# A change to a kernel

A Trainium2 kernel in Tile. Each change is traced through the code before it is run; then its result is given, and at the end why.

## The inputs

From the reference program:

~~~python
D_MODEL = 1024
BATCH = 1
SEQ = 1024
DEPTH = 1
DEC_BATCH = 1
DEC_SEQ = 1024
PAST_LEN = 128
GRID_W = 64
GLA_HEADS = 4
GLA_DK = 64
GLA_DV = 128
GLA_KEY = GLA_HEADS * GLA_DK
GLA_VAL = GLA_HEADS * GLA_DV
GLA_RANK = 16
GLA_TAU = 16.0
GLA_CHUNK = 64
POOL_GROUPS = 4
POOL_GC = 64
POOL_WIDTH = POOL_GROUPS * POOL_GC
POOL_WINDOWS = (2, 4, 8, 16)
NA_HEADS = 4
NA_HD = 64
NA_WIDTH = NA_HEADS * NA_HD
NA_WIN_R = 8
NA_WIN_C = 16
N_BRANCH = 3
D_FF = -(-8 * D_MODEL // (3 * 256)) * 256
DEEPNORM_ALPHA = (2 * DEPTH) ** 0.25
DEEPNORM_BETA = (8 * DEPTH) ** -0.25
LN_EPS = 1e-5
RMS_EPS = 1e-6
IN_SIZES = (GLA_KEY, GLA_KEY, GLA_VAL, GLA_VAL, 2 * GLA_RANK, POOL_WIDTH, 3 * NA_WIDTH, N_BRANCH * D_MODEL)
D_IN = sum(IN_SIZES)
IN_OFFSETS = [int(v) for v in np.cumsum(IN_SIZES)[:-1]]
kernel_name = 'hybrid_gla_pool_natten_encoder'
_first_inputs = setup_inputs
_narrow_inputs = setup_inputs
~~~

The reference program's inputs, by name, type and shape:

~~~text
x_prompt: float32 [1, 1024, 1024]
x_sample: float32 [1, 1024, 1024]
w_in: float32 [1, 1024, 5664]
gla_up_f: float32 [1, 16, 256]
gla_up_b: float32 [1, 16, 256]
gla_bias_f: float32 [1, 256]
gla_bias_b: float32 [1, 256]
gla_norm: float32 [1, 128]
pool_w: float32 [1, 4, 64, 64]
pool_scale: float32 [1, 256]
na_rpb: float32 [1, 4, 15, 31]
w_br_a: float32 [1, 512, 1024]
w_br_b: float32 [1, 256, 1024]
w_br_c: float32 [1, 256, 1024]
w_out: float32 [1, 1024, 1024]
ln1_g: float32 [1, 1024]
ln1_b: float32 [1, 1024]
w_gate: float32 [1, 1024, 2816]
w_up: float32 [1, 1024, 2816]
w_down: float32 [1, 2816, 1024]
ln2_g: float32 [1, 1024]
ln2_b: float32 [1, 1024]
~~~

## The kernel

This version passes the check below. Parts that the changes do not touch are left out, as marked.

~~~python
from collections import deque
import numpy as np
import concourse.bass as bass
import concourse.tile as tile
from concourse import mybir
F32 = mybir.dt.float32
F32R = mybir.dt.float32r
U32 = mybir.dt.uint32
AF = mybir.ActivationFunctionType
ALU = mybir.AluOpType
PSUM = bass.MemoryType.PSUM
DRAM = bass.MemoryType.DRAM
T = 1024
D = 1024
NK = 8
DFF = 2816
NF = DFF // 128
ALPHA = 2.0 ** 0.25
LN_EPS = 1e-5
# ... lines 20 to 29 stand in the diff
class Side:
    def __init__(self):
        self.q = deque()
        self.credit = 0.0
        self.rate = 0.0
    def attach(self, steps, over_us):
        self.q.extend(steps)
        self.rate = len(self.q) / max(over_us, 1e-6)
        self.credit = 0.0
    def tick(self, us):
        self.credit += us * self.rate
        while self.credit >= 1.0 and self.q:
            self.credit -= 1.0
            self.q.popleft()()
    def drain(self):
        while self.q:
            self.q.popleft()()
# ... lines 47 to 57 stand in the diff
    def bank(self, tag="m"):
# ... lines 59 to 106 stand in the diff
            j = 0
            c0 = c0 % 512
        else:
            i, j = k // u["per"], k % u["per"]
        return u["hi"][i][:, j, c0:c0 + n], u["lo"][i][:, j, c0:c0 + n]
    def chunk(self, us, fn, units=(), ahead=AHEAD):
        self.chunks.append(dict(us=us, fn=fn, units=list(units), ahead=ahead))
    def hook(self, fn):
        self.chunk(0.0, fn)
    def run(self):
        order = []
        t = 0.0
        seen = set()
        for c in self.chunks:
            c["t"] = t
# ... lines 122 to 131 stand in the diff
            c["fn"]()
# ... lines 133 to 145 stand in the diff
    def const_gla(self):
        nc, ins, ct, q = self.nc, self.ins, self.ct, self.nc.sync
        self.up = ct([128, 4, 128], "up", F32R)
        raw = self.page("upr")
        raw3 = raw.rearrange("p (h c) -> p h c", h=4)
        nc.vector.memset(raw, 0.0)
        self.zb = ct([128, 4], "zb")
        for i, n in enumerate("fb"):
            for r in range(3):
                q.dma_start(out=raw3[64 * i + 16 * r:64 * i + 16 * r + 16, :, 64 * i:64 * i + 64],
                            in_=ins["gla_up_" + n][0].rearrange("r (h d) -> r h d", h=4))
# ... lines 157 to 164 left out
        def fin():
            nc.scalar.copy(self.up, raw3)
            for p in (32, 96):
                sl = slice(p, p + 32)
                nc.vector.tensor_tensor(out=self.up[sl], in0=raw3[sl], in1=self.up[sl], op=ALU.subtract)
        return [fin]
    def const_gla2(self):
        nc, ins, ct, q = self.nc, self.ins, self.ct, self.nc.sync
# ... lines 173 to 183 left out
    def const_misc(self):
        nc, ins, ct, q = self.nc, self.ins, self.ct, self.nc.sync
# ... lines 186 to 203 left out
        nc, ins, ct, q = self.nc, self.ins, self.ct, self.nc.gpsimd
# ... lines 205 to 233 left out
            def f():
                b = self.bank("s")
                g = self.G[pr][hf][:, j0:j0 + 7, :]
                nc.tensor.matmul(b[:, 0:280], mt[:, 128:256], g.rearrange("p j c -> p (j c)"), start=True, stop=True)
                nc.vector.tensor_copy(g, b[:, 0:280].rearrange("p (j c) -> p j c", j=7))
                bc = lambda x: x.rearrange("p (o c) -> p o c", o=1).to_broadcast([128, 7, 40])
                nc.vector.copy_predicated(g, bc(outm[:, 40 * hf:40 * hf + 40]), bc(mt[:, 0:40]))
            return f
        return [mask] + [fin(pr, hf, j0) for pr in range(2) for hf in range(2) for j0 in (0, 7)]
    def xload(self, s, half, st, hs=(0, 1)):
# ... lines 244 to 250 left out
            def f():
                b = self.bank("s")
                for i in range(4):
                    src = st[4 * half + i, k // 4][:, (k % 4) * 128:(k % 4) * 128 + 128]
                    self.nc.tensor.transpose(b[:, i * 128:(i + 1) * 128], src, self.ident)
                hi, lo = self.page("xTh", F32R), self.page("xTl", F32R)
                self.split_psum(b, hi, lo)
                S.xT[k][half] = Pair(hi, lo)
# ... lines 259 to 264 left out
    def w_cols(self, name, c0, n, k0=0, nk=NK):
        return self.ins[name][0, k0 * 128:(k0 + nk) * 128, c0:c0 + n].rearrange("(k p) c -> p k c", p=128)
    def fm_product(self, b, u, xT, th, last=True):
        for k in range(NK):
            p = xT[k][th]
            self.mm3(b, self.w(u, k, 0, 128), (p.hi, p.lo), k == 0, k == NK - 1)
            if k == 3 or (last and k == 7):
                self.side.tick(12 * MM512)
    def fm_unit(self, S, c0, evac):
        u = self.unit(self.w_cols("w_in", c0, 128), [128, NK, 128])
        for th in range(2):
            def f(th=th):
                b = self.bank("m")
                self.fm_product(b, u, S.xT, th, False)
                evac(b, th)
                self.side.tick(12 * MM512)
            self.chunk(24 * MM512, f, [u])
    def tm_block(self, S, c0, evac):
        us = [self.unit(self.w_cols("w_in", c0, 256, 4 * i, 4), [128, 4, 256]) for i in range(2)]
        def part(tp):
            def f():
# ... lines 286 to 293 left out
                self.side.tick(12 * MM512)
            return f
        for tp in range(4):
            self.chunk(24 * MM512, part(tp), us)
    def cv_lr(self, S):
        nc = self.nc
        S.lrT = [None, None]
        S.cv = self.dram.tile([T, 256], F32, tag="cv", name="cv")
        banks = {}
        ks = ((0, 3), (3, 3), (6, 2))
        for hf in range(2):
            if hf:
# ... lines 306 to 314 stand in the diff
                            if i == 0:
                                banks[t] = self.bank("m")
                            for kk in range(n):
                                k = k0 + kk
                                self.mm3(banks[t][:, 0:288], self.xt(S, k, t), self.w(u, kk, 0, 288), k == 0, k == NK - 1)
                            if i == 2:
                                self.cv_evac(S, banks.pop(t), t)
                        self.side.tick(2 * n * 3 * 0.123)
                    self.chunk(2 * n * 3 * 0.123, f, [u], 2.5)
    def cv_evac(self, S, b, t):
# ... lines 325 to 330 left out
        src = b[:, 256:288].rearrange("p (d r) -> p d r", d=2)
# ... lines 332 to 340 left out
        if t % 4 == 3:
            lrp = S.lrp
            def step():
                b2 = self.bank("s")
                for i in range(4):
                    sl = slice(i * 128, i * 128 + 128)
# ... lines 347 to 358 left out
        st = {}
# ... lines 360 to 441 left out
        def f(b, tp):
            p = self.page("v")
            self.nc.scalar.copy(p, b)
            S.v[pr].append(p)
# ... lines 446 to 448 left out
        def f(b, tp):
            t = self.page("ogt")
            nc.scalar.activation(t, b, AF.Tanh, scale=0.5)
            nc.vector.scalar_tensor_tensor(out=t, in0=t, scalar=1.0, in1=b, op0=ALU.add, op1=ALU.mult)
            t4 = t.rearrange("p (i c) -> p i c", c=128)
            g = self.gn.rearrange("p (o c) -> p o c", o=1).to_broadcast([128, 4, 128])
            nc.gpsimd.tensor_tensor(out=t4, in0=t4, in1=g, op=ALU.mult)
            S.og[pr].append(t)
# ... lines 457 to 460 left out
        st = {}
# ... lines 462 to 465 left out
            def f():
                b = self.bank("s")
                for j in range(4 * b_, 4 * b_ + 4):
                    nc.tensor.transpose(b[:, (j % 4) * 128:(j % 4) * 128 + 128], blk(S.k[h], j), self.ident)
                p = self.page("kt")
                nc.scalar.copy(p, b)
                st.setdefault("kt", []).append(p)
# ... lines 473 to 554 left out
        S.ya = [[None, None] for _ in range(4)]
        steps = []
# ... lines 557 to 586 left out
        steps = []
        S.yb = [[None, None] for _ in range(2)]
# ... lines 589 to 632 left out
        def f(b, th):
            p = self.page("cq")
            self.nc.scalar.activation(p, b, AF.Copy, scale=-0.125)
            S.cq[pr].append(p)
        return f
    def ck_evac(self, S, pr):
        def f(b, th):
            hi, lo = self.page("ckh", F32R), self.page("ckl", F32R)
            self.split_psum(b, hi, lo)
            S.ck[pr].append(Pair(hi, lo))
# ... lines 643 to 645 left out
        S.cvh = []
# ... lines 647 to 653 left out
        st = {}
        S.yc[pr] = [None, None]
# ... lines 656 to 765 left out
    def gate_branch(self, S, br, wname, nk, get_y, first, last):
        nc = self.nc
        per = 512 // (nk * 128)
        ub = None
        for f_ in range(NK):
            if f_ % per == 0:
                ub = self.unit(self.w_cols(wname, f_ * 128, 128 * per, 0, nk), [128, nk, 128 * per])
            ug = self.unit(self.w_cols("w_in", O_GATE + br * D + f_ * 128, 128), [128, NK, 128])
            for th in range(2):
                def f(f_=f_, th=th, ub=ub, ug=ug):
# ... lines 776 to 781 left out
                    ys = get_y()
# ... lines 783 to 792 left out
                    if last:
                        hi, lo = self.page("mh", F32R), self.page("ml", F32R)
                        nc.scalar.activation(hi, m, AF.Copy, scale=0.5)
                        nc.vector.scalar_tensor_tensor(out=lo, in0=m, scalar=0.5, in1=hi, op0=ALU.mult, op1=ALU.subtract)
                        S.m[f_][th] = Pair(hi, lo)
                        if f_ == NK - 1:
                            for k in range(NK):
                                S.xT[k][th] = None
                    if f_ == NK - 1 and th == 1:
                        ys.clear()
                self.chunk((24 + 3 * nk) * MM512, f, [ub, ug])
# ... lines 804 to 853 stand in the diff
            pgs = []
            for h in range(2):
                p = self.page("lnb")
                self.nc.gpsimd.dma_start(out=p, in_=self.ins[name + v][0:1, h * 512:(h + 1) * 512].to_broadcast([128, 512]))
                pgs.append(p)
            S.ln.append(pgs)
# ... lines 860 to 866 stand in the diff
        mv = self.tiny([128, 3], "mv")
        nc.vector.bn_aggr(out=mv[:, 0:2], in_=S.bst.pop(t))
        nc.gpsimd.tensor_scalar(out=mv[:, 2:3], in0=mv[:, 1:2], scalar1=LN_EPS, scalar2=None, op0=ALU.add)
        nc.gpsimd.tensor_tensor(out=mv[:, 2:3], in0=mv[:, 2:3], in1=self.mhalf[:, 0:1], op=ALU.pow)
        S.mv[t] = mv
    def ln_norm(self, pgs, mv):
        for p in pgs:
            self.nc.vector.tensor_scalar(out=p, in0=p, scalar1=mv[:, 0:1], scalar2=mv[:, 2:3], op0=ALU.subtract, op1=ALU.mult)
    def ln1_step(self, S, t, ts):
        if t in ts:
            for h in range(2):
# ... lines 878 to 884 stand in the diff
            src = S.acc[4 * th + i][k // 4][:, (k % 4) * 128:(k % 4) * 128 + 128]
# ... lines 886 to 979 stand in the diff
            self.nc.vector.scalar_tensor_tensor(out=p, in0=p, scalar=S.mv[t][:, 0:1], in1=S.ln[0][h],
                                                op0=ALU.subtract, op1=ALU.mult)
    def ln2_norm(self, S, t, last):
        nc, mv = self.nc, S.mv[t]
        nc.vector.scalar_tensor_tensor(out=mv[:, 0:1], in0=mv[:, 0:1], scalar=-1.0, in1=mv[:, 2:3], op0=ALU.mult, op1=ALU.mult)
        for p in S.acc[t][1 if last else 0:]:
            nc.scalar.activation(p, p, AF.Identity, scale=mv[:, 2:3], bias=mv[:, 0:1])
    def ln2_out(self, S, s, t, last):
        nc = self.nc
        mv = S.mv.pop(t)
# ... lines 990 to 998 left out
        S.acc[t] = None
    def build(self):
        side, n = self.side, len(self.xs)
        Ss = [State() for _ in range(n)]
        for s, S in enumerate(Ss):
            self.sequence(Ss, s)
        self.run()
        side.drain()
    def start(self, S):
        nc = self.nc
        self.ident = self.ct([128, 128], "ident")
# ... lines 1010 to 1020 stand in the diff
        self.advance(0.5)
        for f in first[3:]:
            f()
        gate = self.tiny([128, 1], "gate", 1)
        nc.gpsimd.tensor_copy(gate, st[7, 1][:, 0:1])
        self.early = self.const_gla()
        self.more = self.const_na() + self.const_gla2()
        self.side.attach(self.xt_steps(S, 1, st), 11.0)
    def sequence(self, Ss, s):
        S, n, side, hook = Ss[s], len(self.xs), self.side, self.hook
        first, last = s == 0, s == n - 1
# ... lines 1032 to 1035 left out
        def after_cv():
            side.drain()
            steps = [f for z in zip(self.z_steps(S, 0), self.z_steps(S, 1)) for f in z]
            steps = [lambda: None] * 2 + steps
            if first:
                steps = self.early + steps + self.more
# ... lines 1042 to 1049 left out
        def na0():
            side.drain()
# ... lines 1052 to 1058 left out
        def na1():
            side.drain()
# ... lines 1061 to 1076 left out
        def g0():
            side.drain()
            side.attach(gla(0) + self.pool_steps(S) + [f for z in zip(self.z_steps(S, 2), self.z_steps(S, 3)) for f in z], 100.0)
        hook(g0)
        self.gate_branch(S, 2, "w_br_c", 2, lambda: S.yc, True, False)
        hook(side.drain)
# ... lines 1083 to 1085 left out
        self.tm_block(S, O_OG + 256, self.og_evac(S, 1))
        hook(lambda: side.attach(gla(1) + self.gla_y_steps(S), 98.0))
        self.gate_branch(S, 1, "w_br_b", 2, lambda: S.yb, False, False)
        hook(side.drain)
# ... lines 1090 to 1095 stand in the diff
            if not last:
                self.xload(s + 1, 0, st)
# ... lines 1098 to 1131 stand in the diff
        self.lr_steps = []
        self.c2, self.eq, self.ek = {}, {}, {}
        self.q = [[] for _ in range(4)]
        self.k = [[] for _ in range(4)]
        self.v = [[], []]
        self.og = [[], []]
        self.ya_tok = [[] for _ in range(4)]
        self.pseg = [None, None]
        self.cq = [[], []]
        self.ck = [[], []]
        self.yc = [None, None]
        self.m = [[None, None] for _ in range(NK)]
# ... lines 1144 to 1153 stand in the diff
    w2 = np.ones((128, 128), np.float32) + ident
    lt = (i[:, None] < i[None, :]).astype(np.float32)
    rev = -((i[:, None] // 32 == i[None, :] // 32) & (i[:, None] % 32 + i[None, :] % 32 == 31)).astype(np.float32)
    kc = np.arange(40)[None, :]
    outside = np.zeros((128, 80), np.float32)
    for hf in range(2):
        c0 = np.clip(32 * hf + i % 32 - 8, 0, 48)[:, None] - 24 * hf
        outside[:, 40 * hf:40 * hf + 40] = (kc < c0) | (kc >= c0 + 16)
    rc = np.zeros((128, 2, 16), np.float32)
    for g, w in enumerate((2, 4, 8, 16)):
        t = np.concatenate([np.arange(8), np.arange(T - 8, T)])
# ... lines 1165 to 1170 left out
def kernel(**inputs):
# ... lines 1172 to 1182 left out
    ys = [nc.dram_tensor(f"out_{i}", (1, T, D), _mybir.dt.float32, kind="ExternalOutput").ap() for i in range(2)]
# ... lines 1184 to 1187 left out
~~~

## The check

Each version is built for the chip and then run in the instruction-level simulator with its race detector on. The run must end, and the outputs must be finite and agree with the reference within bounds. A version can fail by a data race, a semaphore race, a deadlock, NaN or inf, wrong values, a read of memory that it has not written, or a refusal by the build. The simulator fills memory that was never written with NaN and refuses most reads of bytes that still belong to an earlier tile. Tile gives a tile its slot at its first write; tiles of one tag take their slots in the order in which the code first writes them, while other ready work may be reordered; a deadlock over slots is found when the kernel is built.

## Change 1, to the kernel above

~~~diff
--- before.py
+++ after.py
@@ -20,10 +20,12 @@
 RMS_EPS = 1e-6
 O_Q, O_K, O_V, O_OG, O_LR, O_PIN, O_CQ, O_CK, O_CV, O_GATE = 0, 256, 512, 1024, 1536, 1568, 1824, 2080, 2336, 2592
 BIG = 1e30
-MM512 = 0.216
-NPAGES = 88
-NRAW = 3
+MM512 = 0.227
+NPAGES = 94
+NRAW = 7
+NP = NF // 2
 AHEAD = 0.5
+PREP = 7.0
 class Pair:
     def __init__(self, hi, lo):
         self.hi, self.lo = hi, lo
@@ -47,11 +49,14 @@
 class Kernel:
     def __init__(self, tc, ins, xs, ys, pools):
         self.tc, self.nc, self.ins, self.xs, self.ys = tc, tc.nc, ins, xs, ys
-        self.const, self.pgp, self.rawp, self.small, self.ps, self.dram = pools
+        self.const, self.pgp, self.small, self.ps, self.dram = pools
         self.side = Side()
         self.order = []
+        self.raws = []
         self.n_dma = 0
+        self.n_prep = 0
         self.n_split = 0
+        self.n_done = 0
         self.chunks = []
     def page(self, name, dt=F32):
         return self.pgp.tile([128, 512], dt, tag="pg", name=name)
@@ -59,48 +64,80 @@
         return self.ps.tile([128, 512], F32, tag=tag, name="ps_" + tag)
     def tiny(self, shape, name, bufs=4):
         return self.small.tile(shape, F32, tag=name, name=name, bufs=bufs)
-    def mm3(self, out, a, b, start, stop):
+    def mm3(self, out, a, b, start, stop, **kw):
         mm = self.nc.tensor.matmul
-        mm(out, a[0], b[0], start=start, stop=False)
-        mm(out, a[0], b[1], start=False, stop=False)
-        mm(out, a[1], b[0], start=False, stop=stop)
+        mm(out, a[0], b[0], start=start, stop=False, **kw)
+        mm(out, a[0], b[1], start=False, stop=False, **kw)
+        mm(out, a[1], b[0], start=False, stop=stop, **kw)
     def split_psum(self, ps, hi, lo):
         self.nc.scalar.copy(hi, ps)
         self.nc.vector.tensor_tensor(out=lo, in0=ps, in1=hi, op=ALU.subtract)
     def unit(self, src, shape):
-        u = dict(src=src, shape=shape)
-        return u
-    def dma_unit(self, u):
-        _, a, b = u["shape"]
-        raw = self.rawp.tile([128, a, b], F32, tag="raw", name="raw")
-        if u.get("multi"):
-            for src, c0, n in u["src"]:
-                self.nc.sync.dma_start(out=raw[:, :, c0:c0 + n], in_=src)
-        else:
-            self.nc.sync.dma_start(out=raw, in_=u["src"])
-        u["raw"] = raw
-    def split_unit(self, u):
-        nc = self.nc
-        _, a, b = u["shape"]
+        _, a, b = shape
         per = max(1, 512 // b)
-        raw = u.pop("raw")
-        his, los = [], []
-        a0 = 0
-        while a0 < a:
+        raws = []
+        for a0 in range(0, a, per):
             n = min(per, a - a0)
             for b0 in range(0, b, 512):
                 w = min(512, b - b0)
-                hi = self.page("wh", F32R)
-                lo = self.page("wl", F32R)
-                hv = hi[:, 0:n * w].rearrange("p (a b) -> p a b", a=n)
-                lv = lo[:, 0:n * w].rearrange("p (a b) -> p a b", a=n)
-                rv = raw[:, a0:a0 + n, b0:b0 + w]
-                nc.scalar.copy(hv, rv)
-                nc.vector.tensor_tensor(out=lv, in0=rv, in1=hv, op=ALU.subtract)
-                his.append(hv)
-                los.append(lv)
-            a0 += n
-        u["hi"], u["lo"], u["per"], u["nb"] = his, los, per, (b + 511) // 512
+                if isinstance(src, list):
+                    part = [(x[:, a0:a0 + n, :], c0, c) for x, c0, c in src]
+                else:
+                    part = [(src[:, a0:a0 + n, b0:b0 + w], 0, w)]
+                raws.append(dict(src=part, n=n, w=w))
+        return dict(raws=raws, per=per, nb=(b + 511) // 512)
+    def quartet_units(self, src):
+        blocks = {}
+        for k, j in ((1, 1), (2, 1), (1, 2), (2, 2)):
+            ap = src(k, j)
+            n, w = ap.shape[1], ap.shape[2]
+            blocks[k, j] = dict(src=[(ap, 0, w)], n=n, w=w)
+        q = dict(blocks=blocks, tmp={})
+        use = {1: ((1, 1),), 2: ((2, 1),), 6: ((1, 1), (1, 2), (2, 2)), 5: (), 7: ((1, 2), (2, 2)), 4: ((2, 1),), 3: ((2, 2),)}
+        return {i: dict(raws=[blocks[x] for x in use[i]], q=q, i=i) for i in use}
+    def dma_raw(self, r):
+        raw = self.page("raw")[:, 0:r["n"] * r["w"]].rearrange("p (a b) -> p a b", a=r["n"])
+        for src, c0, n in r["src"]:
+            self.nc.sync.dma_start(out=raw[:, :, c0:c0 + n], in_=src)
+        r["raw"] = raw
+    def split(self, src, shape=None):
+        hi, lo = self.page("wh", F32R), self.page("wl", F32R)
+        if shape is not None:
+            n = shape * src.shape[2]
+            hi, lo = (x[:, 0:n].rearrange("p (a b) -> p a b", a=shape) for x in (hi, lo))
+        self.nc.scalar.copy(hi, src)
+        self.nc.vector.tensor_tensor(out=lo, in0=src, in1=hi, op=ALU.subtract)
+        return hi, lo
+    def prepare(self, u):
+        if "q" not in u:
+            return
+        q, i = u["q"], u["i"]
+        B = lambda k, j: q["blocks"][k, j]["raw"]
+        tmp, a = q["tmp"], q["blocks"][1, 1]["n"]
+        def comb(name, x, y):
+            p = self.page("wt").rearrange("p (a b) -> p a b", a=a)
+            self.nc.gpsimd.tensor_tensor(out=p, in0=x, in1=y, op=ALU.subtract)
+            tmp[name] = p
+            return p
+        if i == 6:
+            comb(6, B(2, 2), comb(5, B(1, 2), B(1, 1)))
+        elif i == 7:
+            comb(7, B(2, 2), B(1, 2))
+        elif i == 4:
+            comb(4, B(2, 1), tmp[6])
+        elif i != 5:
+            tmp[i] = B(*{1: (1, 1), 2: (2, 1), 3: (2, 2)}[i])
+    def split_unit(self, u):
+        if "q" in u:
+            q = u["q"]
+            src = q["tmp"][u["i"]]
+            u["op"] = self.split(src, q["blocks"][1, 1]["n"])
+            return
+        u["hi"], u["lo"] = [], []
+        for r in u["raws"]:
+            hi, lo = self.split(r.pop("raw"), r["n"])
+            u["hi"].append(hi)
+            u["lo"].append(lo)
     def w(self, u, k, c0, n):
         if u["nb"] > 1:
             i = k * u["nb"] + c0 // 512
@@ -122,10 +159,20 @@
             for u in c["units"]:
                 if id(u) not in seen:
                     seen.add(id(u))
-                    u["t"] = t
+                    u["t"] = t - u.get("lead", 0.0)
                     order.append(u)
             t += c["us"]
+        order.sort(key=lambda u: u["t"])
         self.order = order
+        known = {}
+        for u in order:
+            for r in u["raws"]:
+                if id(r) not in known:
+                    known[id(r)] = len(self.raws)
+                    r["users"] = 0
+                    self.raws.append(r)
+                r["users"] += 1
+            u["need"] = 1 + max([known[id(r)] for r in u["raws"]], default=-1)
         for c in self.chunks:
             if c["us"]:
                 self.advance(c["t"] + c["us"] + c["ahead"])
@@ -133,13 +180,33 @@
     def advance(self, upto):
         order = self.order
         while self.n_split < len(order) and order[self.n_split]["t"] <= upto:
-            self.fetch(self.n_split + 1)
-            self.split_unit(order[self.n_split])
+            u = order[self.n_split]
+            self.advance_prep(self.n_split + 1)
+            self.split_unit(u)
             self.n_split += 1
-        self.fetch(min(len(order), self.n_split + NRAW))
+            for r in u["raws"]:
+                r["users"] -= 1
+            while self.n_done < self.n_dma and not self.raws[self.n_done]["users"]:
+                self.n_done += 1
+        n = self.n_split
+        while n < len(order) and order[n]["t"] <= upto + PREP:
+            n += 1
+        self.advance_prep(n)
+        self.fetch(min(len(self.raws), self.n_done + NRAW))
+    def advance_prep(self, n):
+        while self.n_prep < n:
+            u = self.order[self.n_prep]
+            if "q" in u:
+                self.fetch(u["need"])
+                self.prepare(u)
+            elif self.n_prep == self.n_split:
+                self.fetch(u["need"])
+            else:
+                break
+            self.n_prep += 1
     def fetch(self, n):
         while self.n_dma < n:
-            self.dma_unit(self.order[self.n_dma])
+            self.dma_raw(self.raws[self.n_dma])
             self.n_dma += 1
     def ct(self, shape, name, dt=F32):
         return self.const.tile(shape, dt, tag=name, name=name)
@@ -306,9 +373,8 @@
                 self.hook(self.side.drain)
             for i, (k0, n) in enumerate(ks):
                 src = self.ins["w_in"][0, k0 * 128:(k0 + n) * 128, :]
-                u = dict(src=[(src[:, O_CV:O_CV + 256].rearrange("(k p) c -> p k c", p=128), 0, 256),
-                              (src[:, O_LR:O_LR + 32].rearrange("(k p) c -> p k c", p=128), 256, 32)],
-                         shape=[128, n, 288], multi=True)
+                u = self.unit([(src[:, O_CV:O_CV + 256].rearrange("(k p) c -> p k c", p=128), 0, 256),
+                               (src[:, O_LR:O_LR + 32].rearrange("(k p) c -> p k c", p=128), 256, 32)], [128, n, 288])
                 for j in range(2):
                     def f(i=i, j=j, k0=k0, n=n, u=u, hf=hf):
                         for t in (4 * hf + 2 * j, 4 * hf + 2 * j + 1):
@@ -804,50 +870,44 @@
     def wout(self, S, s):
         nc = self.nc
         S.acc = [[None, None] for _ in range(8)]
-        S.x1T = [[None, None] for _ in range(NK)]
-        S.st1 = {}
+        S.x1f = {}
+        S.xop = {i: [None] * 4 for i in range(1, 8)}
+        S.x1d = self.dram.tile([T, D], F32, tag="x1d", name="x1d")
+        S.x1e = self.dram.tile([T, D], F32, tag="x1e", name="x1e")
         banks = {}
         self.hook(lambda: self.ln_bcast(S, "ln1"))
-        for th in range(2):
-            for ch in range(2):
-                for i in range(4):
-                    src = self.ins["w_out"][0, i * 256:(i + 1) * 256, ch * 512:(ch + 1) * 512].rearrange("(k p) c -> p k c", p=128)
-                    u = self.unit(src, [128, 2, 512])
-                    def f(th=th, ch=ch, i=i, u=u):
-                        for tt in range(4):
-                            t = 4 * th + tt
-                            if i == 0:
-                                banks[tt] = self.bank("m")
-                                if ch == 0:
-                                    S.acc[t] = []
-                                p = self.page("acc")
-                                nc.sync.dma_start(out=p, in_=self.xs[s][0, t * 128:(t + 1) * 128, ch * 512:(ch + 1) * 512])
-                                S.acc[t].append(p)
-                            for kk in range(2):
-                                k = 2 * i + kk
-                                mp = S.m[k][th]
-                                sl = slice(tt * 128, tt * 128 + 128)
-                                self.mm3(banks[tt], (mp.hi[:, sl], mp.lo[:, sl]), self.w(u, kk, 0, 512), k == 0, k == NK - 1)
-                            if tt % 2 == 1:
-                                self.side.tick(12 * MM512)
-                            if i == 3:
-                                a = S.acc[t][ch]
-                                nc.vector.scalar_tensor_tensor(out=a, in0=a, scalar=ALPHA, in1=banks.pop(tt), op0=ALU.mult, op1=ALU.add)
-                        if i == 3 and ch == 1:
-                            for k in range(NK):
-                                S.m[k][th] = None
-                            nop = lambda: None
-                            ts = range(4 * th, 4 * th + 4)
-                            steps = [lambda t=t: self.ln1_step(S, t, ts) for t in range(4 * th, 4 * th + 5)]
-                            steps += [nop] if th == 0 else []
-                            trs = [lambda k=k: self.x1_transpose(S, k, th) for k in range(NK)]
-                            res = [lambda t=t: self.ln1_res(S, t) for t in ts]
-                            if th == 0:
-                                self.side.attach(steps + trs + res, 41.0)
-                            else:
-                                self.side.attach(steps, 7.0)
-                                self.late = [nop] * 4 + trs + res
-                    self.chunk(24 * MM512, f, [u])
+        for ch in range(2):
+            us = []
+            for i in range(4):
+                src = self.ins["w_out"][0, i * 256:(i + 1) * 256, ch * 512:(ch + 1) * 512].rearrange("(k p) c -> p k c", p=128)
+                us.append(self.unit(src, [128, 2, 512]))
+                us[-1]["lead"] = (0.5 if ch else 0.1) * (3 - i) * 24 * MM512
+            for t in range(8):
+                def f(ch=ch, t=t, us=us):
+                    th, tt = t // 4, t % 4
+                    b = self.bank("m")
+                    if ch == 0:
+                        S.acc[t] = []
+                    a = self.page("acc")
+                    nc.sync.dma_start(out=a, in_=self.xs[s][0, t * 128:(t + 1) * 128, ch * 512:(ch + 1) * 512])
+                    S.acc[t].append(a)
+                    sl = slice(tt * 128, tt * 128 + 128)
+                    for k in range(NK):
+                        mp = S.m[k][th]
+                        self.mm3(b, (mp.hi[:, sl], mp.lo[:, sl]), self.w(us[k // 2], k % 2, 0, 512), k == 0, k == NK - 1)
+                        if k % 2 == 1:
+                            self.side.tick(6 * MM512)
+                    nc.vector.scalar_tensor_tensor(out=a, in0=a, scalar=ALPHA, in1=b, op0=ALU.mult, op1=ALU.add)
+                    self.ln_stats(S, t, ch)
+                    if ch == 1 and t:
+                        self.ln_norm(S.acc[t - 1], S.mv.pop(t - 1))
+                    if ch == 1 and t == 4:
+                        self.side.attach([lambda k=k: self.x1_first(S, k) for k in range(NK)], 19.0)
+                    if ch == 1 and t == 7:
+                        self.ln_norm(S.acc[t], S.mv.pop(t))
+                        x2 = self.x1_second(S)
+                        self.side.attach([lambda: self.ln1_spill(S, 0)] + x2[:10] + [lambda: self.ln1_spill(S, 1)] + x2[10:], 20.0)
+                self.chunk(24 * MM512, f, us, 2.0)
     def ln_bcast(self, S, name):
         S.ln = []
         for v in ("_g", "_b"):
@@ -860,7 +920,7 @@
     def ln_stats(self, S, t, h):
         nc = self.nc
         if h == 0:
-            S.bst[t] = self.tiny([128, 2, 6], "bst")
+            S.bst[t] = self.tiny([128, 2, 6], "bst", 9)
         nc.vector.bn_stats(out=S.bst[t][:, h, :], in_=S.acc[t][h])
         if h == 0:
             return
@@ -878,7 +938,7 @@
                 self.ln_stats(S, t, h)
         if t - 1 in ts:
             self.ln_norm(S.acc[t - 1], S.mv.pop(t - 1))
-    def x1_transpose(self, S, k, th):
+    def x1_page(self, S, k, th):
         nc = self.nc
         b = self.bank("s")
         for i in range(4):
@@ -886,94 +946,282 @@
             nc.tensor.transpose(b[:, i * 128:i * 128 + 128], src, self.ident)
         x = self.page("x1f")
         nc.scalar.activation(x, b, AF.Identity, scale=self.g1[:, k:k + 1], bias=self.b1[:, k:k + 1])
+        S.x1f[k, th] = x
+        return x
+    def x1_operand(self, S, i, k, src):
         hi, lo = self.page("x1h", F32R), self.page("x1l", F32R)
-        nc.scalar.copy(hi, x)
-        nc.vector.tensor_tensor(out=lo, in0=x, in1=hi, op=ALU.subtract)
-        S.x1T[k][th] = Pair(hi, lo)
-    def ln1_res(self, S, t):
-        nc = self.nc
-        for h in range(2):
+        self.nc.scalar.copy(hi, src)
+        self.nc.vector.tensor_tensor(out=lo, in0=src, in1=hi, op=ALU.subtract)
+        S.xop[i][k] = (hi, lo)
+    def x1_first(self, S, k):
+        self.x1_operand(S, 1 + k // 4, k % 4, self.x1_page(S, k, 0))
+    def x1_second(self, S):
+        f, tmp = S.x1f, {}
+        def comb(e, x, y, op):
+            p = self.page("x1s")
+            e.tensor_tensor(out=p, in0=x, in1=y, op=op)
+            return p
+        def s2(k):
+            def g():
+                a21, a22 = self.x1_page(S, k, 1), self.x1_page(S, k + 4, 1)
+                tmp[1, k] = comb(self.nc.vector, a21, a22, ALU.add)
+            return g
+        def s2b(k):
+            def g():
+                tmp[2, k] = comb(self.nc.vector, tmp[1, k], f[k, 0], ALU.subtract)
+                self.x1_operand(S, 6, k, tmp[2, k])
+            return g
+        def s1(k):
+            def g():
+                tmp[3, k] = comb(self.nc.gpsimd, f.pop((k, 0)), f.pop((k, 1)), ALU.subtract)
+                self.x1_operand(S, 5, k, tmp.pop((1, k)))
+            return g
+        def s3(k):
+            def g():
+                self.x1_operand(S, 7, k, tmp.pop((3, k)))
+                tmp[4, k] = comb(self.nc.gpsimd, f.pop((k + 4, 0)), tmp.pop((2, k)), ALU.subtract)
+            return g
+        def s4(k):
+            def g():
+                self.x1_operand(S, 4, k, f.pop((k + 4, 1)))
+                self.x1_operand(S, 3, k, tmp.pop((4, k)))
+            return g
+        r = range(4)
+        first = [g for z in zip([s2(k) for k in r] + [lambda: None], [lambda: None] + [s2b(k) for k in r]) for g in z]
+        return first + [s1(k) for k in r] + [s3(k) for k in r] + [s4(k) for k in r]
+    def ln1_spill(self, S, th):
+        for t in range(4 * th, 4 * th + 4):
+            for h in range(2):
+                self.nc.sync.dma_start(out=S.x1d[t * 128:(t + 1) * 128, h * 512:(h + 1) * 512], in_=S.acc[t][h])
+            S.acc[t] = None
+    def ln1_res(self, S, t, h):
+        nc = self.nc
+        at = lambda d: d[t * 128:(t + 1) * 128, h * 512:(h + 1) * 512]
+        st = {}
+        def load():
+            st["p"] = self.page("res")
+            nc.sync.dma_start(out=st["p"], in_=at(S.x1d))
+        def scale():
+            p = st["p"]
+            nc.gpsimd.tensor_tensor(out=p, in0=p, in1=S.ln[0][h], op=ALU.mult)
+            nc.gpsimd.tensor_tensor(out=p, in0=p, in1=S.ln[1][h], op=ALU.add)
+        def store():
+            nc.sync.dma_start(out=at(S.x1e), in_=st.pop("p"))
+        return [load, scale, store]
+    USE = (1, 2, 6, 5, 7, 4, 3)
+    def product_order(self, n, first=1):
+        out = []
+        def emit(*x):
+            if x not in out and x[0] < n:
+                out.append(x)
+        for q in range(first):
+            emit(q, 1)
+            emit(q, 2)
+        for q in range(n):
+            if q == n - 1 and first == 1:
+                for i in (1, 5, 6, 2, 7, 3, 4):
+                    emit(q, i)
+                break
+            for i in (1, 2, 6, 5, 7):
+                emit(q, i)
+            emit(q + 1, 6 if (q + 1, 1) in out else 1)
+            emit(q, 4)
+            emit(q, 3)
+        return out
+    def strassen_banks(self, Q, i, tag="m"):
+        name = {1: "X", 6: "X", 7: "X", 4: "X", 2: "Z", 5: "W", 3: "W"}[i]
+        start = i in (1, 2, 5)
+        if start:
+            Q[name] = self.bank(tag)
+        return Q[name], start
+    def copy_out(self, b, name):
+        p = self.page(name)
+        self.nc.scalar.copy(p, b)
+        return p
+    def gate_up(self, S, at_end):
+        nc = self.nc
+        qs = []
+        for p in range(NP):
+            for n in ("w_gate", "w_up"):
+                src = lambda k, j: self.w_cols(n, (2 * p + j - 1) * 128, 128, 4 * k - 4, 4)
+                qs.append(dict(p=p, gate=n == "w_gate", ops=self.quartet_units(src)))
+        S.ad = [self.dram.tile([128, 4, 14, 128], F32, tag=f"a{p}", name=f"a{p}") for p in range(NP)]
+        si = {}
+        def out(Q, c, src):
+            if Q["gate"]:
+                p = src if src is not Q.get("X") else self.page("si")
+                nc.scalar.activation(p, src, AF.Silu)
+                si[Q["p"], c] = p
+            else:
+                p = si[Q["p"], c]
+                nc.vector.tensor_tensor(out=p, in0=p, in1=src, op=ALU.mult)
+        def add(page, b):
+            nc.vector.tensor_tensor(out=page, in0=page, in1=b, op=ALU.add)
+            return page
+        def product(n, Q, i):
+            def f():
+                b, start = self.strassen_banks(Q, i, "s" if n == 3 and i == 1 else "m")
+                wh, wl = Q["ops"][i]["op"]
+                for k in range(4):
+                    self.mm3(b, (wh[:, k, :], wl[:, k, :]), S.xop[i][k], start and k == 0, k == 3, skip_group_check=True)
+                    if k == 1:
+                        self.side.tick(6 * MM512)
+                Q["ops"][i].pop("op")
+                if i == 1:
+                    Q["s1"] = self.copy_out(b, "s1")
+                elif i == 2:
+                    out(Q, 11, add(Q.pop("s1"), Q.pop("Z")))
+                elif i == 6:
+                    Q["u2"] = self.copy_out(b, "u2")
+                elif i == 7:
+                    u3 = self.copy_out(b, "u3")
+                    out(Q, 22, add(u3, Q["W"]))
+                elif i == 4:
+                    out(Q, 21, Q["X"])
+                    Q.pop("X")
+                elif i == 3:
+                    out(Q, 12, add(Q.pop("u2"), Q.pop("W")))
+                    if not Q["gate"]:
+                        p = Q["p"]
+                        steps = self.a_steps(S, p, {c: si.pop((p, c)) for c in (11, 12, 21, 22)})
+                        if p < 8:
+                            r = [self.ln1_res(S, p, h) for h in range(2)]
+                            steps += [r[0][0], r[1][0], r[0][1], r[1][1], r[0][2], r[1][2]]
+                        self.side.attach(steps, 30.0)
+                self.side.tick(6 * MM512)
+            return f
+        for j, (n, i) in enumerate(self.product_order(2 * NP, 4)):
+            if j == 8:
+                self.hook(self.side.drain)
+            if (n, i) == (2 * NP - 1, 6):
+                self.hook(at_end)
+            self.chunk(12 * MM512, product(n, qs[n], i), [qs[n]["ops"][i]], 5.0)
+    def a_steps(self, S, p, a):
+        nc = self.nc
+        tmp = {}
+        def comb(x, y, op):
+            t = self.page("as")
+            nc.vector.tensor_tensor(out=t, in0=x, in1=y, op=op)
+            return t
+        def operand(i):
+            def f():
+                if i == 1:
+                    src = a[11]
+                elif i == 2:
+                    src = a[12]
+                elif i == 6:
+                    tmp[1] = comb(a[21], a[22], ALU.add)
+                    src = tmp[2] = comb(tmp[1], a[11], ALU.subtract)
+                elif i == 5:
+                    src = tmp.pop(1)
+                elif i == 7:
+                    src = comb(a.pop(11), a.pop(21), ALU.subtract)
+                elif i == 4:
+                    src = a.pop(22)
+                else:
+                    src = comb(a.pop(12), tmp.pop(2), ALU.subtract)
+                tmp["o", i] = self.split(src)
+            return f
+        def store(i):
+            def f():
+                o = 2 * self.USE.index(i)
+                for j, x in enumerate(tmp.pop(("o", i))):
+                    nc.sync.dma_start(out=S.ad[p][:, :, o + j, :], in_=x.bitcast(F32).rearrange("p (t c) -> p t c", t=4))
+            return f
+        nop = lambda: None
+        return [g for z in zip([operand(i) for i in self.USE] + [nop], [nop] + [store(i) for i in self.USE]) for g in z]
+    def down(self, S, s, last, before_last, on_tail, finish):
+        nc = self.nc
+        def row(p):
+            w = self.ins["w_down"][0]
+            return lambda k, j: w[(2 * p + k - 1) * 128:(2 * p + k) * 128, (j - 1) * 512:j * 512].rearrange("p (o c) -> p o c", o=1)
+        parts = [[i, i + 1] for i in range(0, NP - 3, 2)] + [list(range(NP - 3, NP))]
+        qs = []
+        before = MM512 * 21 * 2
+        for part in parts:
+            ops = [self.quartet_units(row(p)) for p in part]
+            for j, i in enumerate(self.USE):
+                for o in ops:
+                    o[i]["lead"] = before * 0.8 * (7 - j) / 7
+            before = MM512 * 21 * 4 * len(part)
+            for t in range(4):
+                qs.append(dict(part=part, t=t, ops=ops, first=part is parts[0], last=part is parts[-1], end=t == 3))
+        def load(Q):
+            def f():
+                if Q["first"]:
+                    for t in (Q["t"], Q["t"] + 4):
+                        S.acc[t] = [self.page("acc") for _ in range(2)]
+                        for h in range(2):
+                            nc.sync.dma_start(out=S.acc[t][h], in_=S.x1e[t * 128:(t + 1) * 128, h * 512:(h + 1) * 512])
+                Q["a"] = []
+                for p in Q["part"]:
+                    pgs = []
+                    for g in range(4):
+                        n = 4 if g < 3 else 2
+                        pg = self.page("a", F32R)[:, 0:n * 128].rearrange("p (o c) -> p o c", o=n)
+                        nc.sync.dma_start(out=pg.bitcast(F32), in_=S.ad[p][:, Q["t"], 4 * g:4 * g + n, :])
+                        pgs.append(pg)
+                    Q["a"].append(pgs)
+            return f
+        def late(f=None):
+            if pend:
+                pend.popleft()()
+            if f is not None:
+                pend.append(f)
+        pend = deque()
+        def add(Q, t, h, b, e=None):
             a = S.acc[t][h]
-            nc.gpsimd.tensor_tensor(out=a, in0=a, in1=S.ln[0][h], op=ALU.mult)
-            nc.gpsimd.tensor_tensor(out=a, in0=a, in1=S.ln[1][h], op=ALU.add)
-    def ffn(self, S, s, before_last, on_tail, finish):
-        nc = self.nc
-        parts = [[2 * p, 2 * p + 1] for p in range(NF // 2 - 2)] + [list(range(NF - 4, NF))]
-        S.a = {}
-        prev = None
-        first = [True] * 16
-        def gu(f_, th, ug, uu):
+            if Q["first"] and e is None:
+                nc.vector.scalar_tensor_tensor(out=a, in0=a, scalar=ALPHA, in1=b, op0=ALU.mult, op1=ALU.add)
+            else:
+                (e or nc.vector).tensor_tensor(out=a, in0=a, in1=b, op=ALU.add)
+        def product(Q, i):
             def f():
-                bg = self.bank("m")
-                bu = self.bank("m")
-                for b, u in ((bg, ug), (bu, uu)):
-                    self.fm_product(b, u, S.x1T, th, b is bg)
-                    if b is bg:
-                        x = self.page("si")
-                        nc.scalar.activation(x, bg, AF.Silu)
-                nc.vector.tensor_tensor(out=x, in0=x, in1=bu, op=ALU.mult)
-                hi, lo = self.page("ah", F32R), self.page("al", F32R)
-                nc.scalar.copy(hi, x)
-                nc.vector.tensor_tensor(out=lo, in0=x, in1=hi, op=ALU.subtract)
-                S.a[f_, th] = Pair(hi, lo)
-                self.side.tick(12 * MM512)
-                if f_ == NF - 1:
-                    for k in range(NK):
-                        S.x1T[k][th] = None
-            return f
-        def down_group(part, uds, t, c):
-            def f():
-                b = self.bank("s")
-                n = len(part)
-                for i, f_ in enumerate(part):
-                    p = S.a[f_, t // 4]
-                    sl = slice((t % 4) * 128, (t % 4) * 128 + 128)
-                    self.mm3(b, (p.hi[:, sl], p.lo[:, sl]), self.w(uds[i], 0, c * 512, 512), i == 0, i == n - 1)
-                a = S.acc[t][c]
-                i = 2 * t + c
-                if first[i]:
-                    first[i] = False
-                    nc.vector.scalar_tensor_tensor(out=a, in0=a, scalar=ALPHA, in1=b, op0=ALU.mult, op1=ALU.add)
-                else:
-                    nc.vector.tensor_tensor(out=a, in0=a, in1=b, op=ALU.add)
-                if c == 1 and t % 4 == 3:
-                    for f_ in part:
-                        S.a.pop((f_, t // 4))
+                n = len(Q["part"])
+                b, start = self.strassen_banks(Q, i)
+                o = 2 * self.USE.index(i)
+                for j in range(n):
+                    pg = Q["a"][j][o // 4]
+                    self.mm3(b, (pg[:, o % 4, :], pg[:, o % 4 + 1, :]), [x[:, 0, :] for x in Q["ops"][j][i]["op"]],
+                             start and j == 0, j == n - 1, skip_group_check=True)
+                t = Q["t"]
+                if i == 1:
+                    Q["s1"] = self.copy_out(b, "s1")
+                elif i == 2:
+                    add(Q, t, 0, Q.pop("Z"))
+                    add(Q, t, 0, Q.pop("s1"), nc.vector)
+                elif i == 6:
+                    Q["u2"] = self.copy_out(b, "u2")
+                elif i == 5:
+                    add(Q, t + 4, 1, Q["W"])
+                elif i == 7:
+                    u3 = self.copy_out(b, "u3")
+                    late(lambda: add(Q, t + 4, 1, u3, nc.vector))
+                elif i == 4:
+                    late()
+                    add(Q, t + 4, 0, Q.pop("X"))
+                    if Q["last"]:
+                        finish(t + 4)
+                elif i == 3:
+                    late()
+                    add(Q, t, 1, Q.pop("W"))
+                    add(Q, t, 1, Q.pop("u2"), nc.vector if Q["last"] else nc.gpsimd)
+                    if Q["last"]:
+                        finish(t)
                 self.side.tick(3 * n * MM512)
             return f
-        for pi, part in enumerate(parts):
-            groups = []
-            if prev is not None:
-                groups = [down_group(prev[0], prev[1], t, c) for t in range(8) for c in range(2)]
-            us = [[self.unit(self.w_cols(n, f_ * 128, 128), [128, NK, 128]) for n in ("w_gate", "w_up")] for f_ in part]
-            todo = [(fi, th) for fi in range(len(part)) for th in range(2)]
-            if pi == 0:
-                todo.sort(key=lambda x: x[1])
-            gi = 0
-            for i, (fi, th) in enumerate(todo):
-                if pi == 0 and i == 1:
-                    self.hook(lambda: (self.side.drain(), self.side.attach(self.late, 10.0)))
-                if pi == 0 and i == 2:
-                    self.hook(self.side.drain)
-                if pi == len(parts) - 1 and i == len(todo) - 1:
-                    self.hook(before_last)
-                self.chunk(48 * MM512, gu(part[fi], th, *us[fi]), us[fi])
-                n = min(len(groups), len(groups) * (i + 1) // 4)
-                while gi < n:
-                    self.chunk(3 * len(prev[0]) * MM512, groups[gi], prev[1])
-                    gi += 1
-            uds = [self.unit(self.ins["w_down"][0, f_ * 128:(f_ + 1) * 128, :].rearrange("p (o c) -> p o c", o=1), [128, 1, 1024])
-                   for f_ in part]
-            prev = (part, uds)
-        part, uds = prev
-        self.hook(on_tail)
-        for t in range(8):
-            for c in range(2):
-                g = down_group(part, uds, t, c)
-                def f(g=g, t=t, c=c):
-                    g()
-                    finish(t, c)
-                self.chunk(3 * len(part) * MM512, f, uds, 2.5)
+        yield load(qs[0])
+        loaded = 1
+        for n, i in self.product_order(len(qs)):
+            Q = qs[n]
+            while loaded < len(qs) and loaded <= n + 1:
+                self.hook(load(qs[loaded]))
+                loaded += 1
+            if Q["last"] and i == 1 and Q["t"] == 0:
+                self.hook(before_last)
+            if Q["last"] and i == 5 and Q["end"]:
+                self.hook(on_tail)
+            self.chunk(3 * len(Q["part"]) * MM512, product(Q, i), [o[i] for o in Q["ops"]], 2.0)
     def ln2_pre(self, S, t):
         for h in (0, 1) if t == 7 else (0,):
             p = S.acc[t][h]
@@ -1010,11 +1258,11 @@
         nc.scalar.dma_start(out=self.ident, in_=self.ins["c_ident"])
         st = {}
         self.xload(0, 0, st, (0,))
-        self.fetch(1)
+        self.fetch(2)
         self.xload(0, 0, st, (1,))
-        self.fetch(2)
+        self.fetch(4)
         self.xload(0, 1, st)
-        self.fetch(3)
+        self.fetch(NRAW)
         first = self.xt_steps(S, 0, st)
         for f in first[0:3]:
             f()
@@ -1090,6 +1338,7 @@
         self.gate_branch(S, 0, "w_br_a", 4, lambda: S.ya, False, True)
         self.wout(S, s)
         st, post = {}, []
+        order = [0, 4, 1, 5, 2, 6, 3, 7]
         def before_last():
             side.drain()
             self.ln_bcast(S, "ln2")
@@ -1098,34 +1347,38 @@
         def on_tail():
             if not last:
                 self.xload(s + 1, 1, st)
-                side.attach(self.xt_steps(Ss[s + 1], 0, st) + self.xt_steps(Ss[s + 1], 1, st), 36.0)
-        def finish(t, c):
-            self.ln_stats(S, t, c)
-            if c == 1:
-                if 0 < t < 7:
-                    self.ln2_norm(S, t - 1, last)
-                if 1 < t < 7:
-                    self.ln2_out(S, s, t - 2, last)
-                if t == 7:
-                    post.extend([lambda: (self.ln2_norm(S, 6, last), self.ln2_out(S, s, 5, last)),
-                                 lambda: (self.ln2_norm(S, 7, last), self.ln2_out(S, s, 6, last)),
-                                 lambda: self.ln2_out(S, s, 7, last)])
-        def finish_last(t, c):
-            if c == 0 and t:
-                self.ln2_norm(S, t - 1, last)
-            if c == 1 and t == 7:
-                self.ln2_out(S, s, t - 1, last)
-            self.ln_stats(S, t, c)
-            if c == 1:
-                self.ln2_pre(S, t)
-                if 0 < t < 7:
-                    self.ln2_out(S, s, t - 1, last)
-                if t == 7:
-                    self.ln2_out(S, s, t, last)
-        self.ffn(S, s, before_last, on_tail, finish_last if last else finish)
+                side.attach(self.xt_steps(Ss[s + 1], 0, st), 9.0)
+        def finish(t):
+            if t > 3:
+                return
+            def stats(t):
+                self.ln_stats(S, t, 0)
+                self.ln_stats(S, t, 1)
+                if last:
+                    self.ln2_pre(S, t)
+            steps = [lambda: stats(t), lambda: stats(t + 4),
+                     lambda: self.ln2_norm(S, t, last), lambda: self.ln2_norm(S, t + 4, last),
+                     lambda: self.ln2_out(S, s, t, last), lambda: self.ln2_out(S, s, t + 4, last)]
+            if t < 3:
+                side.attach(steps, 9.0)
+            else:
+                post.extend(steps)
+        def finish_last(t):
+            if t not in (3, 7):
+                finish(t)
+                return
+            self.ln_stats(S, t, 0)
+            self.ln_stats(S, t, 1)
+            self.ln2_pre(S, t)
+            if t != 7:
+                self.ln2_norm(S, t, last)
+            self.ln2_out(S, s, t, last)
+        down = self.down(S, s, last, before_last, on_tail, finish_last if last else finish)
+        self.gate_up(S, next(down))
+        list(down)
         hook(side.drain)
         if not last:
-            hook(lambda: side.attach(post, 8.0))
+            hook(lambda: side.attach(post + self.xt_steps(Ss[s + 1], 1, st), 20.0))
 class State:
     def __init__(self):
         self.xT = [[None, None] for _ in range(NK)]
@@ -1144,10 +1397,10 @@
         self.mv, self.bst = {}, {}
 def encoder_kernel(tc, ins, xs, ys):
     with tc.tile_pool(name="const", bufs=1) as const, tc.tile_pool(name="pg", bufs=NPAGES) as pgp, \
-            tc.tile_pool(name="raw", bufs=NRAW) as rawp, tc.tile_pool(name="small", bufs=4) as small, \
+            tc.tile_pool(name="small", bufs=4) as small, \
             tc.tile_pool(name="ps", bufs=4, space=PSUM) as ps, tc.tile_pool(name="dr", bufs=2, space=DRAM) as dram:
         with tc.manual_schedule():
-            Kernel(tc, ins, xs, ys, (const, pgp, rawp, small, ps, dram)).build()
+            Kernel(tc, ins, xs, ys, (const, pgp, small, ps, dram)).build()
 def shape_constants():
     i = np.arange(128)
     ident = np.eye(128, dtype=np.float32)
~~~

### Trace

1. The hunks in order.
 - Constants: `NPAGES` 88 to 94, `NRAW` 7, `MM512` 0.227, `PREP`.
 - `__init__`: `rawp` goes; `raws`, `n_prep`, `n_done` come.
 - `unit`, `dma_raw`, `split`, `prepare`: raw data moves into tag "pg"; `quartet_units` makes seven operands from four blocks.
 - `run`, `advance`: sorted order, user counts.
 - `cv_lr`: list source.
 - `wout`: loops `ch`, then `t`; "acc" pages, bank "m".
 - `ln_stats`: "bst" with 9 slots.
 - `x1_*`, `ln1_spill`, `ln1_res`: operands `S.xop`, DRAM tiles `x1d`, `x1e`.
 - `gate_up`, `a_steps`, `down`: seven-product scheme over banks X, Z, W and DRAM tiles `a{p}`.
 - `start`, `sequence`, pools: fetch counts, tails, pool tuple.

2. Space. A page is 512*4 = 2 KiB. Old: 88*2 = 176 KiB plus three raw slots of 4 KiB ([128,8,128]), 188 KiB. New: 94*2 = 188 KiB. "bst" is 48 bytes, padded to 64, so five extra slots add 320 bytes. Growth is small and the constants are partly left out, so no total is formed.

3. Algebra. With A rows as token halves and B as weight blocks, `prepare` gives 5 = B12-B11, 6 = B22-(5), 7 = B22-B12, 4 = B21-(6), which is the negated usual T4. `x1_second` gives 5 = A21+A22, 6 = (5)-A11, 7 = A11-A21, 3 = A12-(6). Bank X gathers P1+P6+P7, then product 4 with its sign already turned: C21. W holds P5 when `add(u3, Q["W"])` runs, giving C22; after P3 it gives C12 with `u2`. All four outputs are right, and `a_steps` repeats the same pattern.

4. Accumulation flags. `start = i in (1, 2, 5)` opens X, Z and W; products 6, 7, 4 go to X and 3 to W with start False. Each group owns a whole bank, so by the Trainium skill's PSUM page, its has_written bits stay set and the later matmuls add. Reads by `copy_out` between products are ordered by tile tracking.

5. Does preparation order hold? `tmp[5]` is made while preparing 6, and 4 reads `tmp[6]`. In `gate_up` first uses run 1, 2, 6, 5, 7, 4, 3 per quartet. In `down` the odd final order 1, 5, 6, 2, 7, 3, 4 belongs to t=3, whose operands are shared with t=0 and already split. Leads shrink along `USE`, so sorting keeps 6 before 5.

6. Is `S.xop` filled before use? `x1_first` is attached at ch=1, t=4 with rate 8/19. Chunks t=5..7 tick 3*4*6*0.227 = 16.3 us, credit 6.9: k=0..5 done. The next attach leaves 26 steps over 20 us, rate 1.3. Product (0,1) needs k=0..3. Its two ticks run three steps, so k=6, 7 and the first spill come before (0,2). Operand 6 follows `if j == 8: self.hook(self.side.drain)`. No None is read.

7. Spills. `ln1_spill(S, 0)` stands behind all `x1_first` in the deque, and `ln1_spill(S, 1)` behind `x2[:10]`, which holds every `x1_page(k, 1)`. No page of `S.acc` is dropped too soon. `ln1_res` for t = p < 8 stores `x1e` long before `load` reads it near the end of `gate_up`.

8. PSUM slots. The preamble holds X0, X1, X2 in "m" while one further slot cycles for Z; X3 takes tag "s". Then (0,5) opens W0 as the fourth "m"; (0,4) and (0,3) free X0 and W0 before (1,5). In `down`, X, W, the next X and a Z fit in four. The last "s" user, `s2`, falls in the first ten or so steps, before X3 at j=6.

9. Page slots at the end of the gate branch. For f_=7, th=1: xT 16, m hi/lo 30 plus one raw m, ya 8, units 6, four `w_out` units 16 (t = end minus 1.6 to 0, all within `AHEAD`), raws 7: 84, plus a temporary or two. Ten below 94; the temporaries stand in left-out lines.

10. Page slots in the last part of `down`, at (t1, 1): operands 7*2*3 = 42, acc 16, a pages 6+12+12 = 30, "lnb" 4, u2 and u3 2; that is 94. If `xload` uses eight pages (lines left out), 102. Is this a deadlock? The pages asked for are the t2 `a` loads, and the copy `s1` queues after them. PE work not needing them still runs: (t1,1), (t0,4), (t0,3), (t1,2). These, with in-place adds, free u3 1, t0's pages 3+3, u2 1 and t1's first pages 3: 11, enough for eight. A stall, not a cycle.

11. The entry to that part, at the old t=3's first product: old operands 28, acc 16, a pages 4+8+12 = 24, new operands 1, 2, 6, 5 for three pairs 24 (their t values are -30.5, -21.4, -15 and -8.6 us against an `upto` of -6.2), raws and "wt" 12. With t=2's `u2` and `u3` that is 106, twelve over. Matmuls (q,1), (q-1,4), (q-1,3), (q,2) free 4+2+2+6 = 14 without a new page of their own. Again a narrow escape, provided PE work passes the blocked writes as other ready work may.

12. Scaling and tails. With `Q["first"]` and no engine given, `add` scales by ALPHA once per slab: i=2 for (t,0), 5 for (t+4,1), 4 for (t+4,0), 3 for (t,1); the partner adds name an engine. Each acc is scaled exactly once. `pend` holds at most one u3, popped at 4 or 3 after its 7.

13. Legality. `gpsimd` operands here are SBUF pages only; PSUM sums go to vector. `pg.bitcast(F32)` keeps the sync DMA free of a cast, which the skill's DMA page gives to the GpSimd queue alone. Whether the builder objects to F32R operands filled by DMA is not in the printed lines.

14. `finish` for t>3 returns at once and t<3 attaches both halves, t and t+4; `finish_last` treats 3 and 7 alone, with `ln2_pre` for 7 reached last in the final order. mv needs at most four slots. For a first sequence, `post + self.xt_steps(...,1,st)` is read when the hook runs, after `post` was filled.

15. Weighing: arithmetic, order and banks close. The riskiest access is the `a` load of the three-pair part against 94 pages, closed by in-place adds and PE releases ahead of the blocked copy; a slot deadlock is the main remaining risk. The forecast is a pass.

Verdict before the run: it passes the check (chance of passing: 66 in 100).

### Result

The version deadlocked.

~~~text
DeadlockException: Deadlock detected!
Tile raw_13021 (needed by I-13022, InstDMACopy from kernel.py::101) is waiting for a slot of tag 'pg' of pool 'pg' (bufs=94); all of that tag's slots are held by a_12787, a_12789, a_12795, a_12797, a_12803, a_12805, a_12883, a_12885, a_12887, a_12889, a_12891, a_12893, a_12895, a_12897, a_12899, a_12901, a_12903, a_12905, acc_11081, acc_11082, acc_11085, acc_11086, acc_11257, acc_11258, acc_11261, acc_11262, acc_11359, acc_11360, acc_11363, acc_11364, acc_11481, acc_11482, acc_11485, acc_11486, lnb_12907, lnb_12909, lnb_12911, lnb_12913, raw_12963, raw_12966, raw_13012, raw_13015, raw_13018, u [cut]
If the tiles on a line above must be live at the same time, raise bufs= for their tag or give some of them another tag.
  line 1437, in kernel: with _tile.TileContext(nc) as tc:
~~~

## Trying a fix

The message, cut after `u`, has `raw_13021` waiting for one of 94 "pg" slots. The shown holders include 18 `a`, 16 `acc`, 4 `lnb` and 5 `raw` pages. Steps of three in the raw numbers fit `cv_lr`, with two DMAs per raw: weights of the next sequence. The code adds 42 operand pages, one `u2` and likely eight from `xload(s + 1, 0, st)`, making 94. Page `u3` comes behind that raw, and (t0,4) cannot overwrite bank X until `u3` has copied it, so PE cannot free t0's six remaining `a` pages. Step 10 counted `xload` but neither these raws nor this dependency. The `down` page scheme, with the raw pages now in tag "pg", set it off while `before_last` kept its early `xload`. One repair is to hold about eight fewer idle pages here. Moving that load to `on_tail`, its first use, supplies them and keeps the product scheme.

~~~diff
--- before.py
+++ after.py
@@ -1343,8 +1343,7 @@
             side.drain()
             self.ln_bcast(S, "ln2")
+        def on_tail():
             if not last:
                 self.xload(s + 1, 0, st)
-        def on_tail():
-            if not last:
                 self.xload(s + 1, 1, st)
                 side.attach(self.xt_steps(Ss[s + 1], 0, st), 9.0)
~~~

The stuck point falls to likely 86 pages, so two raws and `u3` fit. With twelve t2 `a` pages and the next `s1` the count is 102, but (t0,4), (t0,3) and (t1,2) can then free eleven: 91 of 94. At `on_tail` both halves make about 84, since operand 1 and finished `acc` pages are gone. The thin margin of three and temporaries in left-out lines are the risk; a later fault may have been hidden. Chance of passing: 72 in 100.

The patched version passed the check.

The run confirms that the slot cycle is gone in the check, where the outputs also agree; the patched version was not run on a chip. It cures the fault and gives up only the early load of the next sequence's first half, which overlapped the last part of `down`. The counts of 86, 91 and 84 stay unproven, and the eight pages were a guess at left-out `xload` lines. Bounding the prefetch `self.n_done + NRAW` at the sequence's end is another place, untested.

## Why change 1 failed

The deciding rule is the stated one: tiles of one tag are first written in code order, so a page asked for later cannot pass a blocked one. Before the change, `rawp` gave raw weights their own three slots, so prefetch never took a "pg" slot. `down_group` took a fresh bank each time and added it straight into `S.acc`, so no matmul waited on a page copy of a partial sum.

On a chip. The build stops while the instructions are being ordered, so no program exists and nothing reaches a chip.

The trace in hindsight. Step 10 went wrong. It reached the right part but left out the raw pages, though step 9 had counted "raws 7". It placed the pinch at "(t1, 1)" with the t2 `a` loads, whereas the build stopped earlier, around t0's products 5 and 7. Its "PE work not needing them still runs" took `u3` as already written.

With `n_done + NRAW` the count around `u3` is 16 + 42 + 18 + 4 + 1, plus step 10's own eight for `xload`: 89, and seven raws make 96 against 94. Without the eight it is 88, and `u3` fits, as the patched version's pass bears out.

Step 11's narrow escape did hold, as the ids show the build going beyond it. Step 15's "closed by in-place adds and PE releases" fails with step 10, though it named a slot deadlock as the main remaining risk.

To carry over. When weight staging moves into a shared page tag, count the prefetch that runs past the current phase in the peak. While one page of the tag waits for a slot, another counts as freed for it only if its last reader waits on no copy whose own page comes behind the waiting one in that tag's order of first writes.
